# Two-layer transformer with feed-forward, three attention kinds and gated per-layer embeddings

A Trainium2 kernel in Tile, and a series of changes to it. Each change is traced through the code, then its result is given.

The kernel keeps the residual stream transposed in eight `res` tiles of [128, 512] and runs two layers, each of a feed-forward block, token mixing, a second feed-forward block and a gated per-layer input. Weights arrive in `PLAN` order through `fetch`, and each operand of a projection is split into a high and a low float32r part, so that `mm3` forms a product from three TensorE matmuls accumulated in PSUM. ScalarE evaluates the table functions, VectorE does the elementwise work, and the two share the copies. In `mixing`, generator threads for scores, values and the projections of `ORDER` are interleaved by `weave` on the times of a `Clock` model, which fixes the order in which instructions are written. The scheduler orders the engines from the reads and writes of each tile, and a tile takes a pool slot at its first write, once a slot is free.

## The inputs

The reference program's inputs, by name, type and shape:

~~~text
x: float32 [1, 512, 1024]
p: float32 [2, 1, 512, 256]
positions: int32 [1, 512]
norm_ffn1: float32 [2, 1024]
w_ffn1_gu: float32 [2, 1024, 5632]
w_ffn1_down: float32 [2, 2816, 1024]
norm_mix: float32 [2, 1024]
w_in: float32 [2, 1024, 2720]
mla_q_norm: float32 [2, 256]
mla_w_uq: float32 [2, 256, 384]
mla_kv_norm: float32 [2, 128]
mla_w_ukv: float32 [2, 128, 512]
diff_lambda_q1: float32 [2, 64]
diff_lambda_k1: float32 [2, 64]
diff_lambda_q2: float32 [2, 64]
diff_lambda_k2: float32 [2, 64]
diff_subln: float32 [2, 128]
w_out: float32 [2, 1024, 1024]
norm_ffn2: float32 [2, 1024]
w_ffn2_gu: float32 [2, 1024, 5632]
w_ffn2_down: float32 [2, 2816, 1024]
norm_ple: float32 [2, 1024]
w_ple_gate: float32 [2, 1024, 1024]
w_ple_proj: float32 [2, 256, 1024]
norm_final: float32 [1024]
~~~

## The kernel

This version passes the check below. Parts that the changes do not touch are left out, as marked.

~~~python
import math
import numpy as np
import concourse.bass as bass
import concourse.bacc as bacc
import concourse.tile as tile
from concourse import mybir
from concourse.bass_utils import run_bass_kernel_spmd
F32 = mybir.dt.float32
F32R = mybir.dt.float32r
I32 = mybir.dt.int32
AF = mybir.ActivationFunctionType
ALU = mybir.AluOpType
AX = mybir.AxisListType
PSUM = bass.MemoryType.PSUM
P = 128
S = 512
D = 1024
KD = D // P
FF = 2816
NJ = FF // P
HALVES = ((0, 11), (11, 22))
DEPTH = 2
EPS = 1e-6
HALF_ROWS = (slice(0, S // 2), slice(S // 2, S))
NEG = -1.0e30
INV_D = [float.fromhex(v) for v in (
    '0x1.0000000000000p+0', '0x1.8d27600000000p-3', '0x1.3411900000000p-5', '0x1.ddee9e0000000p-8',
    '0x1.72ba420000000p-10', '0x1.1f91f00000000p-12', '0x1.be21880000000p-15', '0x1.5a0f4e0000000p-17')]
INV_M = [float.fromhex(v) for v in (
    '0x1.0000000000000p+0', '0x1.c2ef780000000p-2', '0x1.8d27600000000p-3', '0x1.5dc95a0000000p-4',
    '0x1.3411900000000p-5', '0x1.0f53860000000p-6', '0x1.ddee9e0000000p-8', '0x1.a4ee400000000p-9',
    '0x1.72ba420000000p-10', '0x1.46831a0000000p-11', '0x1.1f91f00000000p-12', '0x1.fa8b860000000p-14',
    '0x1.be21880000000p-15', '0x1.88ec200000000p-16', '0x1.5a0f4e0000000p-17', '0x1.30c94e0000000p-18')]
ORDER = ('sb', 'df', 'sv', 'lat', 'dv', 'heads', 'o0', 'o2', 'o6')
KINDS = ('sb', 'df', 'ml')
def _chunk_plan():
    plan = []
    def ffn(n):
        for lo, hi in HALVES:
            for j in range(lo, hi):
                plan.append((('g', n, j), KD * P))
                plan.append((('v', n, j), KD * P))
            for m in range(KD):
                plan.append((('dn', n, lo, m, 0), 6 * P))
                plan.append((('dn', n, lo, m, 1), 5 * P))
    ffn(1)
    def out(k0, k1):
        step = 8 // (k1 - k0)
        return [(('out', k0, k1, m, m + step), 1024) for m in range(0, KD, step)]
    steps = {
        'sb': [(('in', c * P), KD * P) for c in range(4)],
        'sv': [(('sv', k0, k1), (k1 - k0) * 288) for k0, k1 in ((0, 3), (3, 6), (6, 8))],
        'lat': [(('in', 2304 + c * P), KD * P) for c in range(3)],
        'dv': [(('dv', k0, k0 + 2), 2 * 512) for k0 in range(0, KD, 2)],
        'heads': [(('uq',), 2 * 384), (('ukv',), 512)],
        'df': [(('in', c + m * P), KD * P) for m in range(4) for c in (768, 1280)],
        'o0': out(0, 2), 'o6': out(6, 8), 'o2': out(2, 6),
    }
    for step in ORDER:
        plan += steps[step]
    ffn(2)
    for m in range(KD):
        plan.append((('pg', m), (2 + KD) * P))
    return plan
PLAN = _chunk_plan()
WCOLS = sum(c for _, c in PLAN)
def _layer_weights(z, l):
    def kt(w):
        return w.reshape(-1, P, w.shape[1]).transpose(1, 0, 2)
    gu = {1: kt(z['w_ffn1_gu'][l]), 2: kt(z['w_ffn2_gu'][l])}
    dn = {1: kt(z['w_ffn1_down'][l]), 2: kt(z['w_ffn2_down'][l])}
    order = (64 * np.arange(8)[None, :] + np.arange(64)[:, None]).reshape(-1)
    cols = np.arange(z['w_in'].shape[2])
    cols[768:1792] = 768 + np.concatenate([order, 512 + order])
    win, wout = kt(z['w_in'][l][:, cols]), kt(z['w_out'][l])
    pp, pg = kt(z['w_ple_proj'][l]), kt(z['w_ple_gate'][l])
    uq = z['mla_w_uq'][l].reshape(256, 4, 96)
    rot = uq[:, :, 64:].reshape(256, 2, 2, 2, 16).transpose(0, 1, 3, 2, 4)
    uq = kt(np.concatenate([uq[:, :, :64].reshape(256, 256), rot.reshape(256, 128)], axis=1))
    ukv = z['mla_w_ukv'][l].reshape(P, 4, 128)
    ukv = np.concatenate([ukv[:, :, :64].reshape(P, 256), ukv[:, :, 64:].reshape(P, 256)], axis=1)
    sv = np.concatenate([win[:, :, 512:768], win[:, :, 2688:2720]], axis=2)
    parts = []
    for key, cols in PLAN:
# ... lines 85 to 94 left out
        elif t == 'sv':
            w = sv[:, key[1]:key[2]]
        elif t == 'dv':
            w = win[:, key[1]:key[2], 1792:2304]
        elif t == 'uq':
            w = uq
        elif t == 'ukv':
            w = ukv
        elif t == 'out':
            _, k0, k1, m0, m1 = key
            w = wout[:, k0:k1, m0 * P:m1 * P]
        else:
            c = slice(key[1] * P, (key[1] + 1) * P)
            w = np.concatenate([pp[:, :, c], pg[:, :, c]], axis=1)
        parts.append(np.ascontiguousarray(w).reshape(-1))
        assert parts[-1].size == P * cols, key
    return np.concatenate(parts)
GAINS = (('norm_ffn1', 8), ('norm_mix', 8), ('norm_ffn2', 8), ('norm_ple', 8),
         ('mla_q_norm', 2), ('mla_kv_norm', 1), ('diff_subln', 1))
GCOL = {}
# ... lines 115 to 120 left out
NG = _c + 8
def _constants():
    c = np.zeros((P, 8), np.float32)
    for r in range(P):
        c[r, 0] = INV_D[r % 64 // 8]
        c[r, 1] = -1.0 if r < 64 else 1.0
        c[r, 4] = INV_M[r % 16]
        c[r, 5] = -1.0 if r % 64 < 32 else 1.0
    k, q = np.arange(S)[None, :], np.arange(P)[:, None]
    m_incl = np.where(k >= q, 0.0, NEG).astype(np.float32)
    m_strict = np.where(k > q, 0.0, NEG).astype(np.float32)[:, :P]
    spread = np.zeros((P, 4, P), np.float32)
    for h in range(4):
        spread[32 * h, h] = 1.0
    return np.concatenate([c, np.eye(P, dtype=np.float32), m_strict, m_incl, spread.reshape(P, 4 * P)], axis=1)
# ... lines 136 to 159 left out
class Clock:
    def __init__(self):
        self.now = {'PE': 0.0, 'DVE': 0.0, 'ACT': 0.0, 'DMA': 0.0}
        self.written, self.used, self.free = {}, {}, {}
    @staticmethod
    def name(ap):
        return ap.tensor.name
    def ready(self, ap, engine=None):
        t, by = self.written.get(self.name(ap), (0.0, engine))
        return t + (0.0 if by == engine else 0.2 if by == 'PE' else 0.13)
    def start(self, engine, outs, ins):
        return max([self.now[engine]] + [self.ready(a, engine) for a in ins]
                   + [self.free.get(self.name(a), 0.0) for a in outs])
    def run(self, engine, cost, outs, ins, after=0.0):
        end = self.start(engine, outs, ins) + cost
        self.now[engine] = end
        for a in outs:
            self.written[self.name(a)] = (max(end + after, self.written.get(self.name(a), (0.0,))[0]), engine)
        for a in outs + ins:
            self.used[self.name(a)] = max(end + after, self.used.get(self.name(a), 0.0))
class Meter:
    def __init__(self, eng, clock, name):
        self.eng, self.clock, self.name = eng, clock, name
    def __getattr__(self, method):
# ... lines 184 to 204 left out
class Engines:
    def __init__(self, nc):
        self.clock = Clock()
        self.vector = Meter(nc.vector, self.clock, 'DVE')
        self.scalar = Meter(nc.scalar, self.clock, 'ACT')
        self.tensor = Meter(nc.tensor, self.clock, 'PE')
        self.gpsimd, self.sync = nc.gpsimd, nc.sync
class Norm:
    def __init__(self, body, name, l, operands=True):
        self.b, self.name, self.l, self.operands = body, name, l, operands
        self.x, self.ss, self.last = [], None, None
    def take(self, k):
        if self.operands:
            self.operand(k)
        self.square(k)
    def operand(self, k):
        b = self.b
        if k % 4 == 0:
            self.xh, self.xl = b.quad(name='xh'), b.quad(name='xl')
        xh, xl = self.xh[:, k % 4], self.xl[:, k % 4]
        b.split(xh, xl, b.res[k], b.gain(self.name, self.l, k))
        self.x.append((xh, xl))
    def square(self, k, cols=slice(None)):
        b = self.b
        if self.operands or k < KD - 1:
            sq = b.t2(name='sq')[:, cols]
            b.nc.scalar.activation(sq, b.res[k][:, cols], AF.Square)
        if k == 0:
            self.ss = sq
        elif not self.operands and k == KD - 1:
            self.last = b.t2(name='sql') if self.last is None else self.last
            b.nc.scalar.activation(self.last[:, cols], b.res[k][:, cols], AF.Square)
        else:
            ss = self.ss[:, cols]
            b.nc.vector.tensor_tensor(out=ss, in0=ss, in1=sq, op=ALU.add)
    def rstd(self):
        if self.ss is None:
            for k in range(KD):
                self.square(k)
        return self.b.rsqrt(self.b.colsum([self.ss]), D)
SETS = {AF.Silu: 'silu_and_others', AF.Sin: 'silu_and_others', AF.Sigmoid: 'sigmoid_and_others',
        AF.Exp: 'natural_log_exp_and_others', AF.Ln: 'natural_log_exp_and_others'}
BIAS = 0.5
WINDOW = 4
BANKS = {'bank': 4, 'bank2': 4}
class Body:
    def __init__(self, tc, ctx, a, out, depth=DEPTH):
        self.tc, self.nc, self.a, self.out, self.depth = tc, Engines(tc.nc), a, out, depth
        self.bare = tc.nc
        pool = lambda name, bufs, **kw: ctx.enter_context(tc.tile_pool(name=name, bufs=bufs, **kw))
        self.const = pool('const', 1)
        self.wp = pool('wp', 2)
        self.quads = pool('quads', 10)
        self.temps = pool('temps', 15)
        self.pairs = pool('pairs', 5)
        self.dram = pool('dram', 1, space=bass.MemoryType.DRAM)
        self.stage = pool('stage', 8)
        self.act_set, self.act_load, self.act_users = None, None, []
        self.small = pool('small', 24)
        self.ps = pool('ps', BANKS['bank'], space=PSUM)
        self.ps2 = pool('ps2', BANKS['bank2'], space=PSUM)
        self.any_bank = 0
        self.slots = {kind: [None] * n for kind, n in BANKS.items()}
        self.held = {kind: set() for kind in BANKS}
        self.chunks = [(l, key, cols) for l in range(depth) for key, cols in PLAN]
        self.offs, o = [], 0
        for l in range(depth):
            o = 0
            for _, cols in PLAN:
                self.offs.append(o)
                o += P * cols
        self.fetched, self.loaded, self.next_fetch, self.next_load, self.next_use = {}, {}, 0, 0, 0
    def t2(self, shape=(P, S), dt=F32, name='t2'):
        return self.temps.tile(list(shape), dt, name=name, tag='t2')
    def quad(self, shape=(P, 4, S), dt=F32R, name='q8'):
        return self.quads.tile(list(shape), dt, name=name, tag='q8')
    def sm(self, w=1, name='sm'):
        return self.small.tile([P, w], F32, name=name, tag='sm')
    def act(self, out, in_, func, **kw):
        order = mybir.DependencyInfo(mybir.DependencyClass.NoSync, mybir.DependencyReason.DATA)
        if self.act_set != SETS[func]:
            self.act_set = SETS[func]
            self.act_load = self.bare.scalar.preload_act_table_set(self.act_set)
            self.nc.clock.now['ACT'] += 1.28
            for u in self.act_users:
                self.tc.add_manual_dep(self.act_load.ins, u.ins.name, order, reason='tables')
            self.act_users = []
        i = self.nc.scalar.activation(out, in_, func, **kw)
        self.tc.add_manual_dep(i.ins, self.act_load.ins.name, order, reason='tables')
        self.act_users = self.act_users[-23:] + [i]
    def slot(self, kind):
        used = self.nc.clock.used
        return min((used.get(n, 0.0), i) for i, n in enumerate(self.slots[kind]) if n not in self.held[kind])
    def bank(self, name='bank', kind='bank', hold=False):
        ps = (self.ps if kind == 'bank' else self.ps2).tile([P, S], F32, name=name, tag=kind)
        t, i = self.slot(kind)
        self.slots[kind][i] = ps.tensor.name
        self.nc.clock.free[ps.tensor.name] = t + 0.13
        if hold:
            self.held[kind].add(ps.tensor.name)
        return ps
    def bank2(self, name='bank', hold=False):
        return self.bank(name, 'bank2', hold)
    def done(self, ps):
        for held in self.held.values():
            held.discard(ps.tensor.name)
    @staticmethod
    def at_once(steps):
        while True:
            try:
                next(steps)
            except StopIteration as e:
                return e.value
    def room(self, kind):
        while len(self.held[kind]) >= BANKS[kind]:
            yield 'blocked'
        yield from self.after(self.slot(kind)[0] + 0.13)
    def when(self, *aps):
        yield from self.after(max(self.nc.clock.ready(a) for a in aps))
    def after(self, t):
        if self.nc.clock.now['PE'] < t:
            yield t
    def either(self, name='bank'):
        self.any_bank = (self.any_bank + 1) % 8
        return self.bank(name) if (self.any_bank + 1) * BANKS['bank'] // 8 > self.any_bank * BANKS['bank'] // 8 \
            else self.bank2(name)
    def lighter(self, out, in_):
# ... lines 332 to 335 left out
        return min(t, key=t.get)
    def copy(self, out, in_, scale=None):
        nc = self.nc
        if self.lighter(out, in_) == 'ACT':
            if scale is None:
                nc.scalar.copy(out=out, in_=in_)
            else:
                nc.scalar.activation(out, in_, AF.Copy, scale=scale)
        elif scale is None:
            nc.vector.tensor_copy(out, in_)
        else:
            nc.vector.tensor_scalar(out, in_, scale, None, op0=ALU.mult)
    def st2(self, dt=F32, name='st'):
        return self.stage.tile([P, S], dt, name=name, tag='st')
    def move(self, out, in_, queue=None):
        as_f32 = lambda a: a.bitcast(F32) if a.dtype == F32R else a
        (queue or self.nc.sync).dma_start(out=as_f32(out), in_=as_f32(in_))
        self.nc.clock.run('DMA', 0.5, [out], [in_], 4.6)
    def fetch(self, i):
        l, key, cols = self.chunks[i]
        raw = self.wp.tile([P, cols], F32, name='raw', tag='raw')
        o = self.offs[i]
        self.nc.sync.dma_start(out=raw, in_=self.a['wts'][l, o:o + P * cols].rearrange('(p c) -> p c', p=P))
        self.fetched[i] = raw
    def split_to(self, i):
        while self.next_load <= i:
# ... lines 362 to 365 left out
            hi = self.wp.tile([P, self.chunks[n][2]], F32R, name='whi', tag='whi')
            lo = self.wp.tile([P, self.chunks[n][2]], F32R, name='wlo', tag='wlo')
            self.split(hi, lo, self.fetched.pop(n))
            self.loaded[n] = (hi, lo)
            self.next_load += 1
    def weights(self, l, key, ahead=2):
        i = self.next_use
        last = len(self.chunks) - 1
        assert self.chunks[i][:2] == (l, key), (self.chunks[i], l, key)
        self.split_to(min(i + ahead, last))
        self.next_use += 1
        return self.loaded.pop(i)
    def mm3(self, ps, wh, wl, xh, xl, start, stop):
        mm = self.nc.tensor.matmul
        mm(ps, wh, xh, start=start, stop=False)
        mm(ps, wh, xl, start=False, stop=False)
        mm(ps, wl, xh, start=False, stop=stop)
    def split(self, hi, lo, src, scale=None):
        nc = self.nc
        self.copy(hi, src, scale)
        if scale is None:
            nc.vector.tensor_tensor(out=lo, in0=src, in1=hi.bitcast(F32), op=ALU.subtract)
        else:
            nc.vector.scalar_tensor_tensor(lo, src, scale, hi.bitcast(F32), op0=ALU.mult, op1=ALU.subtract)
# ... lines 390 to 394 left out
    def rsqrt_steps(self, ps, n, y=None, t=None):
        nc = self.nc
        y = self.t2(name='ry') if y is None else y
        t = self.t2(name='rt') if t is None else t
        self.act(y, ps, AF.Ln, scale=1.0 / n, bias=self.eps)
        self.act(y, y, AF.Exp, scale=-0.5)
        nc.scalar.activation(t, y, AF.Square)
        yield from self.when(t)
        nc.vector.scalar_tensor_tensor(t, ps, n * EPS, t, op0=ALU.add, op1=ALU.mult)
        nc.vector.tensor_scalar(t, t, -0.5 / n, 1.5, op0=ALU.mult, op1=ALU.add)
        nc.vector.tensor_tensor(out=t, in0=y, in1=t, op=ALU.mult)
        self.done(ps)
        return t
    def rsqrt(self, ps, n):
        return self.at_once(self.rsqrt_steps(ps, n))
    def gain(self, name, l, k):
        c = GCOL[name, l] + k
        return self.gains[:, c:c + 1]
    def setup(self):
        nc, a = self.nc, self.a
        self.gains = self.const.tile([P, NG], F32, name='gains')
        nc.gpsimd.dma_start(out=self.gains, in_=a['gains'])
        self.fetch(0)
        self.next_fetch = 1
        self.res = [self.const.tile([P, S], F32, name=f'res{k}') for k in range(KD)]
        for k in range(KD):
            nc.sync.dma_start(out=self.res[k], in_=a['xT'][k * P:(k + 1) * P, :])
            if k == 6:
                self.fetch(1)
                self.next_fetch = 2
        cst = self.cst = self.const.tile([P, 8 + P + P + S + 4 * P], F32, name='cst')
        self.cc = cst[:, 0:8]
        self.ident = cst[:, 8:8 + P]
        self.m_strict = cst[:, 8 + P:8 + 2 * P]
        self.m_incl = cst[:, 8 + 2 * P:8 + 2 * P + S]
        self.spread = cst[:, 8 + 2 * P + S:].rearrange('p (h m) -> p h m', h=4)
        self.eps = self.const.tile([P, 1], F32, name='eps')
        nc.vector.memset(self.eps, EPS)
        self.ones = self.const.tile([P, P], F32, name='ones')
        nc.vector.memset(self.ones, 1.0)
    def setup_late(self):
        nc, a = self.nc, self.a
        nc.sync.dma_start(out=self.cst, in_=a['cst'])
        posi = self.t2(dt=I32, name='posi')
        nc.gpsimd.dma_start(out=posi, in_=a['pos'].broadcast_to([P, S]))
        pos = self.t2(name='pos')
        nc.vector.tensor_copy(pos, posi)
        tabs = []
        for c in (0, 4):
            s, co = self.sincos(pos, self.cc[:, c:c + 1])
            st = self.const.tile([P, S], F32, name=f'sin{c}')
            nc.vector.tensor_scalar(st, s, self.cc[:, c + 1:c + 2], None, op0=ALU.mult)
            ct = self.const.tile([P, S], F32, name=f'cos{c}')
            nc.vector.tensor_copy(ct, co)
            tabs.append((ct, st))
        self.rope_d, self.rope_m = tabs
        lam = self.const.tile([P, self.depth], F32, name='lam')
        lv = self.t2((P, DEPTH * 4 * 64), name='lv')
        nc.gpsimd.dma_start(out=lv, in_=a['lam'].broadcast_to([P, DEPTH * 4 * 64]))
        lv = lv.rearrange('p (l f d) -> p l f d', l=DEPTH, f=4)
        pr = self.t2((P, DEPTH, 2, 64), name='lpr')
        for i in range(2):
            nc.vector.tensor_tensor(out=pr[:, :, i], in0=lv[:, :, 2 * i], in1=lv[:, :, 2 * i + 1], op=ALU.mult)
        dot = self.sm(DEPTH * 2, name='ldot')
        nc.vector.tensor_reduce(out=dot, in_=pr.rearrange('p l f d -> p (l f) d'), axis=AX.X, op=ALU.add)
        self.act(dot, dot, AF.Exp)
        self.sub_gain = self.const.tile([P, self.depth], F32, name='sub_gain')
        for l in range(self.depth):
            li = 0.8 - 0.6 * math.exp(-0.3 * l)
            nc.vector.tensor_tensor(out=lam[:, l:l + 1], in0=dot[:, 2 * l:2 * l + 1],
                                    in1=dot[:, 2 * l + 1:2 * l + 2], op=ALU.subtract)
            nc.vector.tensor_scalar(lam[:, l:l + 1], lam[:, l:l + 1], li, None, op0=ALU.add)
            nc.vector.tensor_scalar(self.sub_gain[:, l:l + 1], self.gain('diff_subln', l, 0), 1.0 - li, None,
                                    op0=ALU.mult)
        self.lam = lam
    def sincos(self, pos, inv):
# ... lines 471 to 496 left out
        return s, c
    def ffn(self, l, n, norm, nxt, hook=None):
        nc = self.nc
        x, r = norm.x, None
        for half, (lo, hi) in enumerate(HALVES):
            hid = []
            for q in range(3):
                w = min(4, hi - lo - 4 * q)
                hh, hl = self.quad(name='hh'), self.quad(name='hl')
                hid += [(hh[:, i], hl[:, i]) for i in range(w)]
            for j in range(lo, hi):
                banks = []
                for t in 'gv':
                    wh, wl = self.weights(l, (t, n, j))
                    ps = self.either(t)
                    for k in range(KD):
                        c = slice(k * P, (k + 1) * P)
                        self.mm3(ps, wh[:, c], wl[:, c], x[k][0], x[k][1], k == 0, k == KD - 1)
                    banks.append(ps)
                if r is None:
                    r = norm.rstd()
                g, s, v = self.t2(name='g'), self.t2(name='s'), self.t2(name='v')
                nc.vector.tensor_tensor(out=g, in0=banks[0], in1=r, op=ALU.mult)
                self.act(s, g, AF.Silu)
                nc.vector.tensor_tensor(out=v, in0=banks[1], in1=r, op=ALU.mult)
                nc.vector.tensor_tensor(out=v, in0=v, in1=s, op=ALU.mult)
                self.split(hid[j - lo][0], hid[j - lo][1], v)
                if hook and half == 0 and j == lo + 2:
                    hook()
            for m in range(KD):
                ps = self.either('dn')
                k = 0
                for part in range(2):
                    wh, wl = self.weights(l, ('dn', n, lo, m, part))
                    for i in range(6 - part):
                        c = slice(i * P, (i + 1) * P)
                        self.mm3(ps, wh[:, c], wl[:, c], hid[k][0], hid[k][1], k == 0, k == 10)
                        k += 1
                nc.vector.scalar_tensor_tensor(self.res[m], ps, 0.5, self.res[m], op0=ALU.mult, op1=ALU.add)
                if half == 1:
                    nxt.take(m)
    def proj_t(self, l, key, x, box):
        yield from self.room('bank')
        wh, wl = self.weights(l, key)
# ... lines 541 to 568 left out
    def stack_q(self, st, kind, q, h0):
        qh, ql = self.t2(dt=F32R, name='qh'), self.t2(dt=F32R, name='ql')
        self.split(qh, ql, q)
        def move():
            yield from self.when(qh, ql)
            for h in range(2):
                rows = slice(64 * h, 64 * h + 64)
                t = self.t2(dt=F32R, name='qs')
                self.move(t[0:64], qh[rows])
                self.move(t[64:128], ql[rows])
                st['q', kind, h0 + h] = t
        self.spawn(move())
    def stack_k(self, st, kind, k, h0):
        parts = self.t2(dt=F32R, name='kh'), self.t2(dt=F32R, name='kl')
        self.split(parts[0], parts[1], k)
        def move():
            yield from self.when(*parts)
            for h in range(2):
                rows = slice(64 * h, 64 * h + 64)
                dup = []
                for p in parts:
                    t = self.t2(dt=F32R, name='kdup')
                    self.move(t[0:64], p[rows])
                    self.move(t[64:128], p[rows])
                    dup.append(t)
                st['k', kind, h0 + h] = dup
        self.spawn(move())
    def scores(self, st, kind, h, qt):
        while ('q', kind, h) not in st or ('k', kind, h) not in st:
            yield 'blocked'
        qs, (khh, kll) = st['q', kind, h], st['k', kind, h]
        yield from self.when(qs, khh, kll)
        yield from self.room('bank2')
        ps = self.bank2('sc', hold=True)
        q0 = qt * P
        o = ps[:, 0:S - q0]
        self.nc.tensor.matmul(o, qs[:, q0:q0 + P], khh[:, q0:], start=True, stop=False)
        self.nc.tensor.matmul(o, qs[:, q0:q0 + P], kll[:, q0:], start=False, stop=True)
        return o
    def transposed(self, at, qt, a):
        nb = 4 - qt
        yield from self.when(a)
# ... lines 611 to 616 left out
        self.copy(at[sl], src)
    def weighted(self, ps, at, v):
        for kt in (3, 2, 1, 0):
            n = (kt + 1) * P
            self.nc.tensor.matmul(ps[:, 0:n], v(kt), at[:, kt, 0:n], start=kt == 3, stop=kt == 0)
# ... lines 622 to 667 left out
    def latent_heads(self, l, st):
# ... lines 669 to 711 left out
        st['lat'] = lq, lk
    def latent_ops(self, h, lat):
        lq, lk = lat
        pair, odd = h // 2, h % 2
        rows = slice(64 * odd, 64 * odd + 64)
        a, b = (slice(0, 64), slice(64, P))
        q, k = self.t2(name='qlat'), self.t2(name='klat')
        self.move(q[a], lq[rows, pair])
        self.move(q[b], lq[64 * pair:64 * pair + 64, 2])
        self.move(k[a], lk[rows, pair])
        self.move(k[b], lq[rows, 3])
        return q, k
    def diff_qk(self, l, x, st):
        st['scratch'] = s = self.dram.tile([2, 2, 64, 8, S], F32, name='scratch', tag='scratch')
        for m in range(4):
            for i, c in enumerate((768, 1280)):
                box = []
                yield from self.proj_t(l, ('in', c + m * P), x, box)
                hi, lo = self.t2(dt=F32R, name='dh'), self.t2(dt=F32R, name='dl')
                if m == 0:
                    t = self.rotate(box[0], st['rope'], 64)
                else:
                    t = self.t2(name='dp')
                    self.nc.vector.tensor_tensor(out=t, in0=box[0], in1=st['r'], op=ALU.mult)
                self.split(hi, lo, t)
                self.spawn(self.store(s, m, i, (hi, lo), st))
    def store(self, s, m, i, parts, st):
        yield from self.when(*parts)
        for p, t in enumerate(parts):
            self.move(s[i, p, 16 * m:16 * m + 16].rearrange('d c t -> (d c) t'), t)
        st['stored'] = st.get('stored', 0) + 1
    def diff_ops(self, st, h):
        s, hc = st['scratch'], slice(2 * h, 2 * h + 2)
        a, b = slice(0, 64), slice(64, P)
        q, kh, kl = (self.pairs.tile([P, 2, S], F32R, name='dops', tag='pr') for _ in range(3))
        self.move(q, s[0, :, :, hc].rearrange('p d c t -> (p d) c t'), self.nc.gpsimd)
        for t, half, p in ((kh, a, 0), (kh, b, 0), (kl, a, 1), (kl, b, 1)):
            self.move(t[half], s[1, p, :, hc], self.nc.gpsimd)
        for c in range(2):
            st['q', 'df', 2 * h + c], st['k', 'df', 2 * h + c] = q[:, c], (kh[:, c], kl[:, c])
    def out_proj(self, l, k0, k1, mixed, nxt=None):
        step = 8 // (k1 - k0)
        for m0 in range(0, KD, step):
            wh, wl = self.weights(l, ('out', k0, k1, m0, m0 + step))
            for m in range(m0, m0 + step):
                yield from self.room('bank')
                ps = self.bank('wo')
                for k in range(k0, k1):
                    yield from self.when(wh, wl, *mixed[k])
                    o = ((k - k0) * step + m - m0) * P
                    c = slice(o, o + P)
                    self.mm3(ps, wh[:, c], wl[:, c], mixed[k][0], mixed[k][1], k == k0, k == k1 - 1)
                    yield 'go'
                self.nc.vector.tensor_tensor(out=self.res[m], in0=ps, in1=self.res[m], op=ALU.add)
                if nxt:
                    nxt.take(m)
    def ple_input(self, l):
        pin = []
        for k in range(2):
            t = self.t2(name='pin')
            self.nc.gpsimd.dma_start(out=t, in_=self.a['pT'][l, k * P:(k + 1) * P, :])
            ph, pl = self.t2(dt=F32R, name='ph'), self.t2(dt=F32R, name='pl')
            self.split(ph, pl, t)
            pin.append((ph, pl))
        return pin
    def sb_stage(self, st, h, qt):
        nc = self.nc
        n = S - qt * P
        z = yield from self.scores(st, 'sb', h, qt)
        nc.vector.tensor_tensor(out=z[:, 0:P], in0=z[:, 0:P], in1=self.m_strict, op=ALU.add)
        run, beta = self.st2(name='run')[:, 0:n], self.st2(name='beta')[:, 0:n]
        self.act(run, z, AF.Sigmoid, scale=-0.125)
        self.act(beta, z, AF.Sigmoid, scale=0.125)
        self.done(z)
        yield from self.when(run)
        nc.vector.tensor_tensor_scan(run, run, run, 1.0, ALU.mult, ALU.min)
        yield from self.when(beta)
        nc.vector.tensor_tensor(out=beta[:, 1:n], in0=beta[:, 1:n], in1=run[:, 0:n - 1], op=ALU.mult)
        st['weights', 'sb', h, qt] = beta
    def diff_stage(self, st, l, h, qt):
        nc = self.nc
        n = S - qt * P
        z = []
        for c in range(2):
            ps = yield from self.scores(st, 'df', 2 * h + c, qt)
            z.append(self.masked(ps, n, 0.125))
        sm, r = self.sm(2, name='sum'), self.sm(2, name='rec')
        for c, (e, nm) in enumerate(z):
            yield from self.when(e, nm)
            self.act(e, e, AF.Exp, scale=-1.0, bias=nm, accum_out=sm[:, c:c + 1])
        (e0, _), (e1, _) = z
        yield from self.when(sm)
        nc.vector.reciprocal(r, sm)
        nc.vector.tensor_tensor(out=r[:, 1:2], in0=r[:, 1:2], in1=self.lam[:, l:l + 1], op=ALU.mult)
        yield from self.when(r)
        self.copy(e1, e1, r[:, 1:2])
        yield from self.when(e1)
        nc.vector.scalar_tensor_tensor(e0, e0, r[:, 0:1], e1, op0=ALU.mult, op1=ALU.subtract)
        st['weights', 'df', h, qt] = e0
    def mla_stage(self, st, h, qt):
        nc = self.nc
        q0 = qt * P
# ... lines 814 to 819 left out
        e, nm = self.masked(ps, n, 96.0 ** -0.5)
        yield from self.when(e, nm)
        sm, r = self.sm(name='sum'), self.sm(name='rec')
        self.act(e, e, AF.Exp, scale=-1.0, bias=nm, accum_out=sm)
        yield from self.when(sm)
        nc.vector.reciprocal(r, sm)
        yield from self.when(r)
        self.copy(e, e, r)
        st['weights', 'ml', h, qt] = e
    def join_heads(self, st, h, ats, v, tile0):
        while v not in st:
            yield 'blocked'
        yield from self.when(*ats, st[v])
        yield from self.room('bank2')
        ps = self.bank2('av', hold=True)
        for kt in (3, 2, 1, 0):
            n = (kt + 1) * P
            for i, at in enumerate(ats):
                self.nc.tensor.matmul(ps[64 * i:64 * i + 64, 0:n], st[v][:, kt, 64 * (h + i):64 * (h + i) + 64],
                                      at[:, kt, 0:n], start=kt == 3, stop=kt == 0)
        mh, ml = self.t2(dt=F32R, name='mh'), self.t2(dt=F32R, name='ml')
        self.split(mh, ml, ps)
        self.done(ps)
        st['mixed'][tile0 + h // 2] = (mh, ml)
    def diff_finish(self, st, h, at):
        while 'dv' not in st:
            yield 'blocked'
        yield from self.when(at, st['dv'])
        yield from self.room('bank2')
        ps = self.bank2('dav')
        self.weighted(ps, at, lambda kt: st['dv'][:, kt, h * P:(h + 1) * P])
        o, sq = self.t2(name='do'), self.t2(name='dsq')
        self.copy(o, ps)
        yield from self.when(o)
        self.nc.scalar.activation(sq, o, AF.Square)
        st['do'].append((o, sq))
    def diff_norm(self, st, l):
        nc = self.nc
        while len(st['do']) < 4:
            yield 'blocked'
        yield from self.when(*(sq for _, sq in st['do']))
        yield from self.room('bank2')
        ps = self.bank2('dss', hold=True)
        for h in range(4):
            nc.tensor.matmul(ps[32 * h:32 * h + 32], self.ones[:, 0:32], st['do'][h][1], start=True, stop=True)
        rr = yield from self.rsqrt_steps(ps, P)
        yield from self.when(rr)
        banks = {}
        for h in range(4):
            o = st['do'][h][0]
            for i in (h, h + 1) if h % 2 == 0 else ():
                yield from self.room('bank2')
                banks[i] = self.bank2('drr')
            for i in (h, h + 1) if h % 2 == 0 else ():
                r = slice(32 * i, 32 * i + 32)
                nc.tensor.matmul(banks[i], self.spread[r, i], rr[r], start=True, stop=True)
            nc.vector.tensor_tensor(out=o, in0=o, in1=banks[h], op=ALU.mult)
            mh, ml = self.t2(dt=F32R, name='mh'), self.t2(dt=F32R, name='ml')
            self.split(mh, ml, o, self.sub_gain[:, l:l + 1])
            st['mixed'][2 + h] = (mh, ml)
            yield 'go'
    def until(self, gen, mark):
        for y in gen:
            if y == mark:
                return
            yield y
    def spawn(self, thread, before=None):
        self.threads.insert(self.threads.index(before) if before else 0, thread)
    def weave(self, threads):
        self.threads, now, wait, idle = threads, self.nc.clock.now, {}, 0
        while threads:
            for t in threads:
# ... lines 892 to 910 left out
    def mixing(self, l, norm, nxt):
# ... lines 912 to 935 left out
        def sb_v():
            rt = st['rt']
            vs = self.quad((P, 4, 256), F32, name='vs')
            pe = st['pe'] = self.temps.tile([P, 4, P], F32, name='pe', tag='t2')
# ... lines 940 to 958 left out
        def scores():
            for kind, h, qt in stages:
                while len(under_way) >= WINDOW:
                    yield 'blocked'
                if kind == 'sb':
                    stage = self.sb_stage(st, h, qt)
                elif kind == 'df':
                    while st.get('stored') != 8:
                        yield 'blocked'
                    if h == 0 and qt == 3:
                        self.diff_ops(st, 0)
                    elif h < 3 and qt == 1:
                        self.diff_ops(st, h + 1)
                    stage = self.diff_stage(st, l, h, qt)
                else:
                    while 'lat' not in st:
                        yield 'blocked'
                    for i in range(min(h + 2, 4) if qt == 3 else 0):
                        if ('ops', i) not in st:
                            st['ops', i] = self.latent_ops(i, st['lat'])
                    stage = self.mla_stage(st, h, qt)
                under_way.append((kind, h, qt))
                self.spawn(stage, scores)
                yield 'go'
        def values():
            for kind, h, qt in stages:
                while ('weights', kind, h, qt) not in st:
                    yield 'blocked'
                if qt == 3:
                    at = self.quad(dt=F32, name='at')
                yield from self.transposed(at, qt, st.pop(('weights', kind, h, qt)))
                under_way.pop(0)
                yield 'go'
                if qt == 0:
                    if kind == 'df':
                        finish = self.diff_finish(st, h, at)
                    elif h % 2 == 0:
                        even = at
                        continue
                    else:
                        finish = self.join_heads(st, h - 1, (even, at), 'vs' if kind == 'sb' else 'vm',
                                                 0 if kind == 'sb' else 6)
                    self.spawn(finish, values)
                    yield 'go'
        def out(k0, k1):
            while any(k not in st['mixed'] for k in range(k0, k1)):
                yield 'blocked'
            yield from self.out_proj(l, k0, k1, st['mixed'], nxt if ORDER[-1] == f'o{k0}' else None)
        steps = {
            'sb': start, 'sv': sb_v, 'dv': diff_v,
            'lat': lambda: self.latents(l, x, st), 'heads': lambda: self.latent_heads(l, st),
            'df': lambda: self.diff_qk(l, x, st),
            'o0': lambda: out(0, 2), 'o6': lambda: out(6, 8), 'o2': lambda: out(2, 6),
        }
        def fill():
            for step in ORDER:
                yield from steps[step]()
        values, scores = values(), scores()
        st['scores'] = scores
        self.weave([values, self.diff_norm(st, l), scores, fill()])
    def ple(self, l, pin, norm, nxt):
        nc = self.nc
        x, r = norm.x, None
        for m in range(KD):
            wh, wl = self.weights(l, ('pg', m))
            proj, ps = self.bank2('pp'), self.bank('pg')
            for bank, xs, w0 in ((proj, pin, 0), (ps, x, 2)):
                for k, (xh, xl) in enumerate(xs):
                    c = slice((w0 + k) * P, (w0 + k + 1) * P)
                    self.mm3(bank, wh[:, c], wl[:, c], xh, xl, k == 0, k == len(xs) - 1)
            if r is None:
                r = norm.rstd()
            parts = (slice(0, S),) if m < KD - 1 or nxt.operands else HALF_ROWS
            t = self.t2(name='gate')
            for c in parts:
                nc.vector.tensor_tensor(out=t[:, c], in0=ps[:, c], in1=r[:, c], op=ALU.mult)
                self.act(t[:, c], t[:, c], AF.Sigmoid)
            for c in parts:
                nc.vector.tensor_tensor(out=t[:, c], in0=t[:, c], in1=proj[:, c], op=ALU.mult)
                nc.vector.tensor_tensor(out=self.res[m][:, c], in0=t[:, c], in1=self.res[m][:, c], op=ALU.add)
                if len(parts) > 1:
                    nxt.square(m, c)
            if len(parts) == 1:
                nxt.take(m)
    def final(self, norm):
        nc = self.nc
        steps = []
        y, r = self.t2(name='ry'), self.t2(name='rt')
        for c in HALF_ROWS:
            ps = self.bank('sum')[:, c]
            nc.tensor.matmul(ps, self.ones, norm.ss[:, c], start=True, stop=False)
            nc.tensor.matmul(ps, self.ones, norm.last[:, c], start=False, stop=True)
            steps.append(self.rsqrt_steps(ps, D, y[:, c], r[:, c]))
        while steps:
            steps = [s for s in steps if next(s, None) is not None]
        for k in range(KD):
            t = self.t2(name='fin')
            nc.vector.scalar_tensor_tensor(t, self.res[k], self.gain('norm_final', 0, k), r, op0=ALU.mult,
                                           op1=ALU.mult)
            nc.sync.dma_start(out=self.out[k * P:(k + 1) * P, :], in_=t)
    def run(self):
        norm = lambda name, l, **kw: Norm(self, name, l, **kw)
        self.setup()
        n1 = norm('norm_ffn1', 0)
        self.split_to(0)
        for k in range(KD):
            n1.operand(k)
        for l in range(self.depth):
            nm, n2, npl = (norm(n, l) for n in ('norm_mix', 'norm_ffn2', 'norm_ple'))
            self.ffn(l, 1, n1, nm, hook=self.setup_late if l == 0 else None)
            self.mixing(l, nm, n2)
            pin = []
            self.ffn(l, 2, n2, npl, hook=lambda: pin.extend(self.ple_input(l)))
            n1 = norm('norm_ffn1', l + 1) if l + 1 < self.depth else norm('norm_final', 0, operands=False)
            self.ple(l, pin, npl, n1)
        self.final(n1)
def body(tc, a, out, depth=DEPTH):
    from contextlib import ExitStack
    with ExitStack() as ctx:
        Body(tc, ctx, a, out, depth).run()
def kernel(**inputs):
    z = {k: np.asarray(v) for k, v in inputs.items()}
    arrays = _layout(z)
    nc = bacc.Bacc('TRN2', target_bir_lowering=False, num_devices=1)
    aps = {k: nc.dram_tensor(f'in_{k}', v.shape, mybir.dt.from_np(v.dtype), kind='ExternalInput').ap()
           for k, v in arrays.items()}
    out = nc.dram_tensor('out', (D, S), F32, kind='ExternalOutput').ap()
# ... lines 1086 to 1090 left out
~~~

## The check

Each version is built for the chip and then run in the instruction-level simulator with its race detector on. The run must end, and the outputs must be finite and agree with the reference within bounds. A version can fail by a data race (a PSUM bank conflict among them), a semaphore race, a deadlock, NaN or inf, wrong values, a read of memory that it has not written, or a refusal by the build. The simulator fills memory that was never written with NaN and refuses most reads of bytes that still belong to an earlier tile. Tile gives a tile its slot at its first write; tiles of one tag take their slots in the order in which the code first writes them, while other ready work may be reordered; a deadlock over slots is found when the kernel is built.

## Change 1, to the kernel above

This one passes the check and is taken as given; some later changes start from it.

~~~diff
--- before.py
+++ after.py
@@ -31,7 +31,7 @@
     '0x1.3411900000000p-5', '0x1.0f53860000000p-6', '0x1.ddee9e0000000p-8', '0x1.a4ee400000000p-9',
     '0x1.72ba420000000p-10', '0x1.46831a0000000p-11', '0x1.1f91f00000000p-12', '0x1.fa8b860000000p-14',
     '0x1.be21880000000p-15', '0x1.88ec200000000p-16', '0x1.5a0f4e0000000p-17', '0x1.30c94e0000000p-18')]
-ORDER = ('sb', 'df', 'sv', 'lat', 'dv', 'heads', 'o0', 'o2', 'o6')
+ORDER = ('sb', 'df', 'sv', 'lat', 'dv', 'heads', 'o0', 'o2', 'pp', 'o6')
 KINDS = ('sb', 'df', 'ml')
 def _chunk_plan():
     plan = []
@@ -55,12 +55,13 @@
         'heads': [(('uq',), 2 * 384), (('ukv',), 512)],
         'df': [(('in', c + m * P), KD * P) for m in range(4) for c in (768, 1280)],
         'o0': out(0, 2), 'o6': out(6, 8), 'o2': out(2, 6),
+        'pp': [(('pp', m, m + 4), 2 * 4 * P) for m in range(0, KD, 4)],
     }
     for step in ORDER:
         plan += steps[step]
     ffn(2)
     for m in range(KD):
-        plan.append((('pg', m), (2 + KD) * P))
+        plan.append((('pg', m), KD * P))
     return plan
 PLAN = _chunk_plan()
 WCOLS = sum(c for _, c in PLAN)
@@ -103,9 +104,10 @@
         elif t == 'out':
             _, k0, k1, m0, m1 = key
             w = wout[:, k0:k1, m0 * P:m1 * P]
+        elif t == 'pp':
+            w = pp[:, :, key[1] * P:key[2] * P]
         else:
-            c = slice(key[1] * P, (key[1] + 1) * P)
-            w = np.concatenate([pp[:, :, c], pg[:, :, c]], axis=1)
+            w = pg[:, :, key[1] * P:(key[1] + 1) * P]
         parts.append(np.ascontiguousarray(w).reshape(-1))
         assert parts[-1].size == P * cols, key
     return np.concatenate(parts)
@@ -255,7 +257,7 @@
         self.const = pool('const', 1)
         self.wp = pool('wp', 2)
         self.quads = pool('quads', 10)
-        self.temps = pool('temps', 15)
+        self.temps = pool('temps', 18)
         self.pairs = pool('pairs', 5)
         self.dram = pool('dram', 1, space=bass.MemoryType.DRAM)
         self.stage = pool('stage', 8)
@@ -765,7 +767,7 @@
                 self.nc.vector.tensor_tensor(out=self.res[m], in0=ps, in1=self.res[m], op=ALU.add)
                 if nxt:
                     nxt.take(m)
-    def ple_input(self, l):
+    def ple_proj(self, l, st):
         pin = []
         for k in range(2):
             t = self.t2(name='pin')
@@ -773,7 +775,20 @@
             ph, pl = self.t2(dt=F32R, name='ph'), self.t2(dt=F32R, name='pl')
             self.split(ph, pl, t)
             pin.append((ph, pl))
-        return pin
+        st['ple'] = []
+        for m0 in range(0, KD, 4):
+            wh, wl = self.weights(l, ('pp', m0, m0 + 4))
+            for m in range(4):
+                yield from self.room('bank')
+                yield from self.when(wh, wl, *pin[0], *pin[1])
+                ps = self.bank('pp')
+                for k in range(2):
+                    c = slice((k * 4 + m) * P, (k * 4 + m + 1) * P)
+                    self.mm3(ps, wh[:, c], wl[:, c], pin[k][0], pin[k][1], k == 0, k == 1)
+                t = self.t2(name='ppj')
+                self.copy(t, ps)
+                st['ple'].append(t)
+                yield 'go'
     def sb_stage(self, st, h, qt):
         nc = self.nc
         n = S - qt * P
@@ -1007,7 +1022,7 @@
         steps = {
             'sb': start, 'sv': sb_v, 'dv': diff_v,
             'lat': lambda: self.latents(l, x, st), 'heads': lambda: self.latent_heads(l, st),
-            'df': lambda: self.diff_qk(l, x, st),
+            'df': lambda: self.diff_qk(l, x, st), 'pp': lambda: self.ple_proj(l, st),
             'o0': lambda: out(0, 2), 'o6': lambda: out(6, 8), 'o2': lambda: out(2, 6),
         }
         def fill():
@@ -1016,16 +1031,16 @@
         values, scores = values(), scores()
         st['scores'] = scores
         self.weave([values, self.diff_norm(st, l), scores, fill()])
-    def ple(self, l, pin, norm, nxt):
+        return st['ple']
+    def ple(self, l, proj, norm, nxt):
         nc = self.nc
         x, r = norm.x, None
         for m in range(KD):
             wh, wl = self.weights(l, ('pg', m))
-            proj, ps = self.bank2('pp'), self.bank('pg')
-            for bank, xs, w0 in ((proj, pin, 0), (ps, x, 2)):
-                for k, (xh, xl) in enumerate(xs):
-                    c = slice((w0 + k) * P, (w0 + k + 1) * P)
-                    self.mm3(bank, wh[:, c], wl[:, c], xh, xl, k == 0, k == len(xs) - 1)
+            ps = self.either('pg')
+            for k in range(KD):
+                c = slice(k * P, (k + 1) * P)
+                self.mm3(ps, wh[:, c], wl[:, c], x[k][0], x[k][1], k == 0, k == KD - 1)
             if r is None:
                 r = norm.rstd()
             parts = (slice(0, S),) if m < KD - 1 or nxt.operands else HALF_ROWS
@@ -1034,7 +1049,7 @@
                 nc.vector.tensor_tensor(out=t[:, c], in0=ps[:, c], in1=r[:, c], op=ALU.mult)
                 self.act(t[:, c], t[:, c], AF.Sigmoid)
             for c in parts:
-                nc.vector.tensor_tensor(out=t[:, c], in0=t[:, c], in1=proj[:, c], op=ALU.mult)
+                nc.vector.tensor_tensor(out=t[:, c], in0=t[:, c], in1=proj[m][:, c], op=ALU.mult)
                 nc.vector.tensor_tensor(out=self.res[m][:, c], in0=t[:, c], in1=self.res[m][:, c], op=ALU.add)
                 if len(parts) > 1:
                     nxt.square(m, c)
@@ -1066,11 +1081,10 @@
         for l in range(self.depth):
             nm, n2, npl = (norm(n, l) for n in ('norm_mix', 'norm_ffn2', 'norm_ple'))
             self.ffn(l, 1, n1, nm, hook=self.setup_late if l == 0 else None)
-            self.mixing(l, nm, n2)
-            pin = []
-            self.ffn(l, 2, n2, npl, hook=lambda: pin.extend(self.ple_input(l)))
+            proj = self.mixing(l, nm, n2)
+            self.ffn(l, 2, n2, npl)
             n1 = norm('norm_ffn1', l + 1) if l + 1 < self.depth else norm('norm_final', 0, operands=False)
-            self.ple(l, pin, npl, n1)
+            self.ple(l, proj, npl, n1)
         self.final(n1)
 def body(tc, a, out, depth=DEPTH):
     from contextlib import ExitStack
~~~

## Change 2, on top of change 1

~~~diff
--- before.py
+++ after.py
@@ -70,7 +70,9 @@
         return w.reshape(-1, P, w.shape[1]).transpose(1, 0, 2)
     gu = {1: kt(z['w_ffn1_gu'][l]), 2: kt(z['w_ffn2_gu'][l])}
     dn = {1: kt(z['w_ffn1_down'][l]), 2: kt(z['w_ffn2_down'][l])}
-    order = (64 * np.arange(8)[None, :] + np.arange(64)[:, None]).reshape(-1)
+    order = [64 * np.arange(8)[:, None] + d + np.arange(n)[None, :] for d, n in
+             ((0, 8), (8, 8), (16, 16), (32, 16), (48, 16))]
+    order = np.concatenate([o.reshape(-1) for o in order])
     cols = np.arange(z['w_in'].shape[2])
     cols[768:1792] = 768 + np.concatenate([order, 512 + order])
     win, wout = kt(z['w_in'][l][:, cols]), kt(z['w_out'][l])
@@ -349,10 +351,10 @@
             nc.vector.tensor_scalar(out, in_, scale, None, op0=ALU.mult)
     def st2(self, dt=F32, name='st'):
         return self.stage.tile([P, S], dt, name=name, tag='st')
-    def move(self, out, in_, queue=None):
+    def move(self, out, in_):
         as_f32 = lambda a: a.bitcast(F32) if a.dtype == F32R else a
-        (queue or self.nc.sync).dma_start(out=as_f32(out), in_=as_f32(in_))
-        self.nc.clock.run('DMA', 0.5, [out], [in_], 4.6)
+        self.nc.sync.dma_start(out=as_f32(out), in_=as_f32(in_))
+        self.nc.clock.run('DMA', 0.65, [out], [in_], 2.0)
     def fetch(self, i):
         l, key, cols = self.chunks[i]
         raw = self.wp.tile([P, cols], F32, name='raw', tag='raw')
@@ -421,10 +423,11 @@
         self.res = [self.const.tile([P, S], F32, name=f'res{k}') for k in range(KD)]
         for k in range(KD):
             nc.sync.dma_start(out=self.res[k], in_=a['xT'][k * P:(k + 1) * P, :])
-            if k == 6:
+            if k == 3:
                 self.fetch(1)
                 self.next_fetch = 2
-        cst = self.cst = self.const.tile([P, 8 + P + P + S + 4 * P], F32, name='cst')
+        cst = self.const.tile([P, 8 + P + P + S + 4 * P], F32, name='cst')
+        nc.gpsimd.dma_start(out=cst, in_=a['cst'])
         self.cc = cst[:, 0:8]
         self.ident = cst[:, 8:8 + P]
         self.m_strict = cst[:, 8 + P:8 + 2 * P]
@@ -436,7 +439,6 @@
         nc.vector.memset(self.ones, 1.0)
     def setup_late(self):
         nc, a = self.nc, self.a
-        nc.sync.dma_start(out=self.cst, in_=a['cst'])
         posi = self.t2(dt=I32, name='posi')
         nc.gpsimd.dma_start(out=posi, in_=a['pos'].broadcast_to([P, S]))
         pos = self.t2(name='pos')
@@ -724,7 +726,7 @@
         self.move(k[b], lq[rows, 3])
         return q, k
     def diff_qk(self, l, x, st):
-        st['scratch'] = s = self.dram.tile([2, 2, 64, 8, S], F32, name='scratch', tag='scratch')
+        st['scratch'] = s = self.dram.tile([2, 2, 8, 64, S], F32, name='scratch', tag='scratch')
         for m in range(4):
             for i, c in enumerate((768, 1280)):
                 box = []
@@ -740,15 +742,18 @@
     def store(self, s, m, i, parts, st):
         yield from self.when(*parts)
         for p, t in enumerate(parts):
-            self.move(s[i, p, 16 * m:16 * m + 16].rearrange('d c t -> (d c) t'), t)
+            if m == 0:
+                self.move(s[i, p, :, 0:8], t[0:64])
+                self.move(s[i, p, :, 8:16], t[64:128])
+            else:
+                self.move(s[i, p, :, 16 * m:16 * m + 16], t)
         st['stored'] = st.get('stored', 0) + 1
     def diff_ops(self, st, h):
         s, hc = st['scratch'], slice(2 * h, 2 * h + 2)
         a, b = slice(0, 64), slice(64, P)
         q, kh, kl = (self.pairs.tile([P, 2, S], F32R, name='dops', tag='pr') for _ in range(3))
-        self.move(q, s[0, :, :, hc].rearrange('p d c t -> (p d) c t'), self.nc.gpsimd)
-        for t, half, p in ((kh, a, 0), (kh, b, 0), (kl, a, 1), (kl, b, 1)):
-            self.move(t[half], s[1, p, :, hc], self.nc.gpsimd)
+        for t, half, i, p in ((q, a, 0, 0), (q, b, 0, 1), (kh, a, 1, 0), (kh, b, 1, 0), (kl, a, 1, 1), (kl, b, 1, 1)):
+            self.move(t[half], s[i, p, hc].rearrange('c d t -> d c t'))
         for c in range(2):
             st['q', 'df', 2 * h + c], st['k', 'df', 2 * h + c] = q[:, c], (kh[:, c], kl[:, c])
     def out_proj(self, l, k0, k1, mixed, nxt=None):
@@ -980,10 +985,9 @@
                 elif kind == 'df':
                     while st.get('stored') != 8:
                         yield 'blocked'
-                    if h == 0 and qt == 3:
-                        self.diff_ops(st, 0)
-                    elif h < 3 and qt == 1:
-                        self.diff_ops(st, h + 1)
+                    for i in range(min(h + 2, 4) if qt == 3 else 0):
+                        if ('q', 'df', 2 * i) not in st:
+                            self.diff_ops(st, i)
                     stage = self.diff_stage(st, l, h, qt)
                 else:
                     while 'lat' not in st:
@@ -1061,8 +1065,7 @@
         y, r = self.t2(name='ry'), self.t2(name='rt')
         for c in HALF_ROWS:
             ps = self.bank('sum')[:, c]
-            nc.tensor.matmul(ps, self.ones, norm.ss[:, c], start=True, stop=False)
-            nc.tensor.matmul(ps, self.ones, norm.last[:, c], start=False, stop=True)
+            nc.tensor.matmul(ps, self.ones, norm.ss[:, c], start=True, stop=True)
             steps.append(self.rsqrt_steps(ps, D, y[:, c], r[:, c]))
         while steps:
             steps = [s for s in steps if next(s, None) is not None]
~~~

The differential query and key columns, `scratch` and its transfers are laid out head-first, `cst` loads in `setup`, and `final` sums with one matmul per half. Two things are to be checked: whether `INV_D[r % 64 // 8]` gives each row of the `m == 0` tile the frequency of its column in `order`, and whether `norm.ss` holds all eight squares when `final` reads it.

With the new `order`, the first 128 columns come from the pairs `(0, 8)` and `(8, 8)`. Row r of the `m == 0` tile, for r below 64, holds dimension r % 8 of column block r // 8; rows 64 to 127 hold dimensions 8 to 15 of the same blocks. `diff_qk` passes this tile to `rotate` with 64, so rows r and r + 64 form one rotary pair with frequency index r % 8. `_constants` still writes `c[r, 0] = INV_D[r % 64 // 8]`, which is the block number. Row 1 gets 1.0 where its dimension needs 0.194, and only eight of the 64 pairs, those with r // 8 equal to r % 8, are right. The differential scores turn with position at wrong rates from layer 0 on.

`norm_final` has `operands=False`, so its `square` at k = 7 writes `self.last` and adds nothing to `ss`. `final` now multiplies `norm.ss` alone and misses one square of eight. This second fault acts only after both layers, on a residual that the rotation has already spoiled. The output is finite and wrong.

Verdict: it gives wrong values.

Result: the version gave wrong values.

~~~text
output 0 (1, 512, 1024): relative error 6.149e-01 (under 2e-2 is asked for); farthest at (0, 426, 809): 15.562699317932129 for -11.043829917907715
~~~

## Change 3, on top of change 1

~~~diff
--- before.py
+++ after.py
@@ -70,7 +70,9 @@
         return w.reshape(-1, P, w.shape[1]).transpose(1, 0, 2)
     gu = {1: kt(z['w_ffn1_gu'][l]), 2: kt(z['w_ffn2_gu'][l])}
     dn = {1: kt(z['w_ffn1_down'][l]), 2: kt(z['w_ffn2_down'][l])}
-    order = (64 * np.arange(8)[None, :] + np.arange(64)[:, None]).reshape(-1)
+    order = [64 * np.arange(8)[:, None] + d + np.arange(n)[None, :] for d, n in
+             ((0, 8), (8, 8), (16, 16), (32, 16), (48, 16))]
+    order = np.concatenate([o.reshape(-1) for o in order])
     cols = np.arange(z['w_in'].shape[2])
     cols[768:1792] = 768 + np.concatenate([order, 512 + order])
     win, wout = kt(z['w_in'][l][:, cols]), kt(z['w_out'][l])
@@ -124,7 +126,7 @@
 def _constants():
     c = np.zeros((P, 8), np.float32)
     for r in range(P):
-        c[r, 0] = INV_D[r % 64 // 8]
+        c[r, 0] = INV_D[r % 8]
         c[r, 1] = -1.0 if r < 64 else 1.0
         c[r, 4] = INV_M[r % 16]
         c[r, 5] = -1.0 if r % 64 < 32 else 1.0
@@ -214,7 +216,7 @@
 class Norm:
     def __init__(self, body, name, l, operands=True):
         self.b, self.name, self.l, self.operands = body, name, l, operands
-        self.x, self.ss, self.last = [], None, None
+        self.x, self.ss = [], None
     def take(self, k):
         if self.operands:
             self.operand(k)
@@ -228,14 +230,10 @@
         self.x.append((xh, xl))
     def square(self, k, cols=slice(None)):
         b = self.b
-        if self.operands or k < KD - 1:
-            sq = b.t2(name='sq')[:, cols]
-            b.nc.scalar.activation(sq, b.res[k][:, cols], AF.Square)
+        sq = b.t2(name='sq')[:, cols]
+        b.nc.scalar.activation(sq, b.res[k][:, cols], AF.Square)
         if k == 0:
             self.ss = sq
-        elif not self.operands and k == KD - 1:
-            self.last = b.t2(name='sql') if self.last is None else self.last
-            b.nc.scalar.activation(self.last[:, cols], b.res[k][:, cols], AF.Square)
         else:
             ss = self.ss[:, cols]
             b.nc.vector.tensor_tensor(out=ss, in0=ss, in1=sq, op=ALU.add)
@@ -349,10 +347,10 @@
             nc.vector.tensor_scalar(out, in_, scale, None, op0=ALU.mult)
     def st2(self, dt=F32, name='st'):
         return self.stage.tile([P, S], dt, name=name, tag='st')
-    def move(self, out, in_, queue=None):
+    def move(self, out, in_):
         as_f32 = lambda a: a.bitcast(F32) if a.dtype == F32R else a
-        (queue or self.nc.sync).dma_start(out=as_f32(out), in_=as_f32(in_))
-        self.nc.clock.run('DMA', 0.5, [out], [in_], 4.6)
+        self.nc.sync.dma_start(out=as_f32(out), in_=as_f32(in_))
+        self.nc.clock.run('DMA', 0.65, [out], [in_], 2.0)
     def fetch(self, i):
         l, key, cols = self.chunks[i]
         raw = self.wp.tile([P, cols], F32, name='raw', tag='raw')
@@ -421,10 +419,11 @@
         self.res = [self.const.tile([P, S], F32, name=f'res{k}') for k in range(KD)]
         for k in range(KD):
             nc.sync.dma_start(out=self.res[k], in_=a['xT'][k * P:(k + 1) * P, :])
-            if k == 6:
+            if k == 3:
                 self.fetch(1)
                 self.next_fetch = 2
-        cst = self.cst = self.const.tile([P, 8 + P + P + S + 4 * P], F32, name='cst')
+        cst = self.const.tile([P, 8 + P + P + S + 4 * P], F32, name='cst')
+        nc.gpsimd.dma_start(out=cst, in_=a['cst'])
         self.cc = cst[:, 0:8]
         self.ident = cst[:, 8:8 + P]
         self.m_strict = cst[:, 8 + P:8 + 2 * P]
@@ -436,7 +435,6 @@
         nc.vector.memset(self.ones, 1.0)
     def setup_late(self):
         nc, a = self.nc, self.a
-        nc.sync.dma_start(out=self.cst, in_=a['cst'])
         posi = self.t2(dt=I32, name='posi')
         nc.gpsimd.dma_start(out=posi, in_=a['pos'].broadcast_to([P, S]))
         pos = self.t2(name='pos')
@@ -724,7 +722,7 @@
         self.move(k[b], lq[rows, 3])
         return q, k
     def diff_qk(self, l, x, st):
-        st['scratch'] = s = self.dram.tile([2, 2, 64, 8, S], F32, name='scratch', tag='scratch')
+        st['scratch'] = s = self.dram.tile([2, 2, 8, 64, S], F32, name='scratch', tag='scratch')
         for m in range(4):
             for i, c in enumerate((768, 1280)):
                 box = []
@@ -740,15 +738,18 @@
     def store(self, s, m, i, parts, st):
         yield from self.when(*parts)
         for p, t in enumerate(parts):
-            self.move(s[i, p, 16 * m:16 * m + 16].rearrange('d c t -> (d c) t'), t)
+            if m == 0:
+                self.move(s[i, p, :, 0:8], t[0:64])
+                self.move(s[i, p, :, 8:16], t[64:128])
+            else:
+                self.move(s[i, p, :, 16 * m:16 * m + 16], t)
         st['stored'] = st.get('stored', 0) + 1
     def diff_ops(self, st, h):
         s, hc = st['scratch'], slice(2 * h, 2 * h + 2)
         a, b = slice(0, 64), slice(64, P)
         q, kh, kl = (self.pairs.tile([P, 2, S], F32R, name='dops', tag='pr') for _ in range(3))
-        self.move(q, s[0, :, :, hc].rearrange('p d c t -> (p d) c t'), self.nc.gpsimd)
-        for t, half, p in ((kh, a, 0), (kh, b, 0), (kl, a, 1), (kl, b, 1)):
-            self.move(t[half], s[1, p, :, hc], self.nc.gpsimd)
+        for t, half, i, p in ((q, a, 0, 0), (q, b, 0, 1), (kh, a, 1, 0), (kh, b, 1, 0), (kl, a, 1, 1), (kl, b, 1, 1)):
+            self.move(t[half], s[i, p, hc].rearrange('c d t -> d c t'))
         for c in range(2):
             st['q', 'df', 2 * h + c], st['k', 'df', 2 * h + c] = q[:, c], (kh[:, c], kl[:, c])
     def out_proj(self, l, k0, k1, mixed, nxt=None):
@@ -980,10 +981,9 @@
                 elif kind == 'df':
                     while st.get('stored') != 8:
                         yield 'blocked'
-                    if h == 0 and qt == 3:
-                        self.diff_ops(st, 0)
-                    elif h < 3 and qt == 1:
-                        self.diff_ops(st, h + 1)
+                    for i in range(min(h + 2, 4) if qt == 3 else 0):
+                        if ('q', 'df', 2 * i) not in st:
+                            self.diff_ops(st, i)
                     stage = self.diff_stage(st, l, h, qt)
                 else:
                     while 'lat' not in st:
@@ -1061,8 +1061,7 @@
         y, r = self.t2(name='ry'), self.t2(name='rt')
         for c in HALF_ROWS:
             ps = self.bank('sum')[:, c]
-            nc.tensor.matmul(ps, self.ones, norm.ss[:, c], start=True, stop=False)
-            nc.tensor.matmul(ps, self.ones, norm.last[:, c], start=False, stop=True)
+            nc.tensor.matmul(ps, self.ones, norm.ss[:, c], start=True, stop=True)
             steps.append(self.rsqrt_steps(ps, D, y[:, c], r[:, c]))
         while steps:
             steps = [s for s in steps if next(s, None) is not None]
~~~

The differential columns and `scratch` become head-first with `INV_D[r % 8]`, `diff_ops` runs a head ahead on `nc.sync`, and `Norm` drops `last`. Two things are to be checked: whether `order`, `INV_D`, `store` and `diff_ops` agree on which head and dimension each row holds, and whether the five `pr` slots can serve two heads' three tiles each without a wait that never ends.

In tile 0 of the new `order`, row 8h + d holds dimension d of block h, and rows 64 to 127 hold dimensions 8 to 15 likewise, so `INV_D[r % 8]` is the frequency of each pair. In tile m above 0, row 16h + j holds dimension 16m + j. `store` sends these rows to `0:8`, `8:16` and `16 * m:16 * m + 16` of every block, and `diff_ops` reads `s[i, p, hc]` with dimensions on partitions: query high and low stacked in `q`, key high doubled in `kh`, key low doubled in `kl`.

At head 0 with qt 3, six `pr` tiles meet five slots. The sixth, head 1's `kl`, waits for a tile of head 0, whose `scores` read only head 0's three placed tiles. Head 2's `q` and `kh` then take head 0's other slots, and its `kl` waits on head 1. Every wait points to an earlier head. `spawn(stage, scores)` lists head 0's stages before head 1's, and stage (1, 3) enters only after (0, 3) is popped. Ready transfers may pass the waiting move on `nc.sync`. With `last` gone, `square` adds the square at k = 7 to `ss`, a half at a time, so `final` sums all eight.

Verdict: it passes the check.

Result: the version passed the check.

## Change 4, on top of change 3

~~~diff
--- before.py
+++ after.py
@@ -216,7 +216,7 @@
 class Norm:
     def __init__(self, body, name, l, operands=True):
         self.b, self.name, self.l, self.operands = body, name, l, operands
-        self.x, self.ss = [], None
+        self.x, self.ss, self.last = [], None, None
     def take(self, k):
         if self.operands:
             self.operand(k)
@@ -230,10 +230,14 @@
         self.x.append((xh, xl))
     def square(self, k, cols=slice(None)):
         b = self.b
-        sq = b.t2(name='sq')[:, cols]
-        b.nc.scalar.activation(sq, b.res[k][:, cols], AF.Square)
+        if self.operands or k < KD - 1:
+            sq = b.t2(name='sq')[:, cols]
+            b.nc.scalar.activation(sq, b.res[k][:, cols], AF.Square)
         if k == 0:
             self.ss = sq
+        elif not self.operands and k == KD - 1:
+            self.last = b.t2(name='sql') if self.last is None else self.last
+            b.nc.scalar.activation(self.last[:, cols], b.res[k][:, cols], AF.Square)
         else:
             ss = self.ss[:, cols]
             b.nc.vector.tensor_tensor(out=ss, in0=ss, in1=sq, op=ALU.add)
@@ -255,7 +259,7 @@
         self.const = pool('const', 1)
         self.wp = pool('wp', 2)
         self.quads = pool('quads', 10)
-        self.temps = pool('temps', 18)
+        self.temps = pool('temps', 15)
         self.pairs = pool('pairs', 5)
         self.dram = pool('dram', 1, space=bass.MemoryType.DRAM)
         self.stage = pool('stage', 8)
@@ -433,6 +437,9 @@
         nc.vector.memset(self.eps, EPS)
         self.ones = self.const.tile([P, P], F32, name='ones')
         nc.vector.memset(self.ones, 1.0)
+        self.select = self.const.tile([P, 2 * P - 32], F32, name='select')
+        nc.vector.memset(self.select, 0.0)
+        nc.vector.memset(self.select[:, 96:128], 1.0)
     def setup_late(self):
         nc, a = self.nc, self.a
         posi = self.t2(dt=I32, name='posi')
@@ -842,21 +849,21 @@
         yield from self.when(r)
         self.copy(e, e, r)
         st['weights', 'ml', h, qt] = e
-    def join_heads(self, st, h, ats, v, tile0):
+    def join_heads(self, st, h, at, v, tile0):
         while v not in st:
             yield 'blocked'
-        yield from self.when(*ats, st[v])
-        yield from self.room('bank2')
-        ps = self.bank2('av', hold=True)
-        for kt in (3, 2, 1, 0):
-            n = (kt + 1) * P
-            for i, at in enumerate(ats):
-                self.nc.tensor.matmul(ps[64 * i:64 * i + 64, 0:n], st[v][:, kt, 64 * (h + i):64 * (h + i) + 64],
-                                      at[:, kt, 0:n], start=kt == 3, stop=kt == 0)
-        mh, ml = self.t2(dt=F32R, name='mh'), self.t2(dt=F32R, name='ml')
-        self.split(mh, ml, ps)
-        self.done(ps)
-        st['mixed'][tile0 + h // 2] = (mh, ml)
+        yield from self.when(at, st[v])
+        if h % 2 == 0:
+            yield from self.room('bank2')
+            st['av'] = self.bank2('av', hold=True)
+        ps = st['av']
+        rows = slice(64 * (h % 2), 64 * (h % 2) + 64)
+        self.weighted(ps[rows], at, lambda kt: st[v][:, kt, 64 * h:64 * h + 64])
+        if h % 2 == 1:
+            mh, ml = self.t2(dt=F32R, name='mh'), self.t2(dt=F32R, name='ml')
+            self.split(mh, ml, ps)
+            self.done(ps)
+            st['mixed'][tile0 + h // 2] = (mh, ml)
     def diff_finish(self, st, h, at):
         while 'dv' not in st:
             yield 'blocked'
@@ -877,19 +884,15 @@
         yield from self.room('bank2')
         ps = self.bank2('dss', hold=True)
         for h in range(4):
-            nc.tensor.matmul(ps[32 * h:32 * h + 32], self.ones[:, 0:32], st['do'][h][1], start=True, stop=True)
+            nc.tensor.matmul(ps, self.select[:, 96 - 32 * h:96 - 32 * h + P], st['do'][h][1], start=h == 0, stop=h == 3)
         rr = yield from self.rsqrt_steps(ps, P)
         yield from self.when(rr)
-        banks = {}
         for h in range(4):
             o = st['do'][h][0]
-            for i in (h, h + 1) if h % 2 == 0 else ():
-                yield from self.room('bank2')
-                banks[i] = self.bank2('drr')
-            for i in (h, h + 1) if h % 2 == 0 else ():
-                r = slice(32 * i, 32 * i + 32)
-                nc.tensor.matmul(banks[i], self.spread[r, i], rr[r], start=True, stop=True)
-            nc.vector.tensor_tensor(out=o, in0=o, in1=banks[h], op=ALU.mult)
+            yield from self.room('bank2')
+            ps = self.bank2('drr')
+            nc.tensor.matmul(ps, self.spread[:, h], rr, start=True, stop=True)
+            nc.vector.tensor_tensor(out=o, in0=o, in1=ps, op=ALU.mult)
             mh, ml = self.t2(dt=F32R, name='mh'), self.t2(dt=F32R, name='ml')
             self.split(mh, ml, o, self.sub_gain[:, l:l + 1])
             st['mixed'][2 + h] = (mh, ml)
@@ -1007,12 +1010,8 @@
                 if qt == 0:
                     if kind == 'df':
                         finish = self.diff_finish(st, h, at)
-                    elif h % 2 == 0:
-                        even = at
-                        continue
                     else:
-                        finish = self.join_heads(st, h - 1, (even, at), 'vs' if kind == 'sb' else 'vm',
-                                                 0 if kind == 'sb' else 6)
+                        finish = self.join_heads(st, h, at, 'vs' if kind == 'sb' else 'vm', 0 if kind == 'sb' else 6)
                     self.spawn(finish, values)
                     yield 'go'
         def out(k0, k1):
~~~

`Norm.square` again puts the last square in `last`, `temps` shrinks to 15, `join_heads` runs once per head, and `diff_norm` uses `select` and full-height `spread` matmuls. Two things are to be checked: whether 15 `t2` slots cover all tiles alive beside the eight `ppj` tiles, and whether the sum that `final` takes from `norm.ss` includes the square of every `res` tile.

The eight `ppj` tiles hold eight of the 15 `t2` slots until `ple` reads them. In `o6`, four `mixed` tiles, `ss` and `sq` stand beside them, 14 in all; in `ffn`, `r`, `g`, `s` and `v` make 12; later `ss` and `sq` of the next norm make 10. The other seven slots turn over. A first write waits for its slot, so a smaller pool can delay tiles or deadlock the build, but alters no value in them.

In the last layer `ple` receives `norm('norm_final', 0, operands=False)` as `nxt`. For m from 0 to 6, `nxt.take(m)` gathers seven squares in `ss`. At m = 7, `nxt.square(m, c)` runs once per half; `if self.operands or k < KD - 1` is false, and the `elif` branch writes `self.last[:, cols]` with no add into `ss`. `final` has one matmul per half, on `norm.ss[:, c]` with `start=True, stop=True`, and reads no `last`. It sums 896 of 1024 squares per token, while `rsqrt_steps(ps, D, ...)` divides by 1024. With squares spread evenly over the tiles, `r` is too large by the root of 8/7, about 1.07, and it scales every output element.

Verdict: it gives wrong values.

Result: the version gave wrong values.

~~~text
output 0 (1, 512, 1024): relative error 6.921e-02 (under 2e-2 is asked for); farthest at (0, 356, 739): 40.467594146728516 for 37.38037109375
~~~
